# A change to a kernel

A Trainium2 kernel in raw Bass. Each change is traced through the code before it is run; then its result is given, and at the end why.

## The inputs

From the reference program:

~~~python
D_MODEL = 1024
BATCH = 1
SEQ = 512
DEPTH = 1
CHUNK = 64
N_LEFT_CHUNKS = 8
BAND = (N_LEFT_CHUNKS + 1) * CHUNK
A_HEADS = 8
A_HEAD_DIM = 64
A_WIDTH = A_HEADS * A_HEAD_DIM
REL_CLIP = 256
B_HEADS = 8
B_HEAD_DIM = 64
B_WIDTH = B_HEADS * B_HEAD_DIM
IDX_HEADS = 8
IDX_DIM = 32
TOPK_MAX = 256
Q_BLOCK = 128
ROPE_THETA = 500000.0
ROT_DIM_B = B_HEAD_DIM // 4
ROT_DIM_IDX = IDX_DIM // 4
EPS = 1e-6
NEG = -1e30
SPLIT_SIZES = (
    A_WIDTH, A_WIDTH, A_WIDTH, A_WIDTH,
    B_WIDTH, B_HEAD_DIM, B_HEAD_DIM, B_WIDTH,
    IDX_HEADS * IDX_DIM, IDX_DIM, IDX_HEADS,
    D_MODEL, D_MODEL,
)
IN_WIDTH = sum(SPLIT_SIZES)
DEPTH_2 = 2
N_MIXERS = 2
N_A_LAYERS = (DEPTH_2 + 1) // 2
N_B_LAYERS = DEPTH_2 // 2
HG_HEADS = 6
HG_KDIM = 128
HG_VDIM = 128
HG_CHUNK = 64
HG_F = HG_HEADS * HG_KDIM
HG_V = HG_HEADS * HG_VDIM
MLA_HEADS = 6
MLA_Q_LORA = 384
MLA_KV_LORA = 256
MLA_NOPE = 128
MLA_ROPE = 64
MLA_QK = MLA_NOPE + MLA_ROPE
MLA_VDIM = 128
ROPE_THETA_2 = 10000.0
MIX_W = 768
def setup_inputs(seed=0):
    out = dict(first_inputs(seed))
    for name, value in second_inputs(seed + 1).items():
        if name != "x":
            out[name + "_2"] = value
    return out
def setup_inputs(seed=0):
    import zlib
    import numpy as np
    out = dict(_drawn_inputs(seed))
    spreads = {}
    factors = {'norm_gain': 3.452,
     'b_merge': 8.0,
     'rel_bias': 5.569,
     'mix_norm_g_2': 3.402,
     'ffn_norm_g_2': 2.84,
     'mem_norm_g_2': 8.0,
     'mem_q_norm_g_2': 8.0,
     'mem_k_norm_g_2': 8.0,
     'conv_b_2': 2.913,
     'hg_lb_logits_2': 2.902,
     'hg_out_norm_g_2': 4.622,
     'mla_qa_norm_g_2': 8.0,
     'mla_kva_norm_g_2': 8.0,
     'mla_q_norm_g_2': 8.0,
     'mla_k_norm_g_2': 8.0}
    for name, (base, spread) in spreads.items():
        noise = np.random.default_rng([zlib.crc32(name.encode()), seed]).standard_normal(out[name].shape)
        drawn = base * np.exp(spread * noise) if base else spread * noise
        out[name] = __import__('jax').numpy.asarray(drawn.astype(out[name].dtype))
    for name, factor in factors.items():
        out[name] = (out[name] * factor).astype(out[name].dtype)
    return out
~~~

## The kernel

This version passes the check below. Parts that the changes do not touch are left out, as marked.

~~~python
from contextlib import ExitStack
import numpy as np
import concourse.bass as bass
from concourse import mybir
F32 = mybir.dt.float32
F32R = mybir.dt.float32r
I32 = mybir.dt.int32
I8 = mybir.dt.int8
ALU = mybir.AluOpType
ACT = mybir.ActivationFunctionType
P = 128
TOK = 512
NT = TOK // P
D = 1024
KD = D // P
# ... lines 16 to 21 left out
DH = 64
# ... lines 23 to 26 left out
HG = 6
LEVELS = [64, 32, 16, 8, 4, 2, 1]
MLH = 6
FF = 22
# ... lines 31 to 36 left out
for _name, _n in (("norm_gain", KD), ("final_gain", KD), ("mix0", KD), ("mix1", KD), ("ffn0", KD),
                  ("ffn1", KD), ("mem0", KD), ("mem1", KD), ("bm0", KD), ("bm1", KD), ("mq0", 1),
                  ("mq1", 1), ("mk0", 1), ("mk1", 1), ("lb", 3 * HG), ("onorm", 1), ("qa", 3),
                  ("kva", 2), ("qn", 2), ("kn", 2), ("inv", 1), ("eps", 3)):
    _col(_name, _n)
NCOL = sum(c for _, c in COLS.values())
class Job:
# ... lines 44 to 60 stand in the diff
        add(f"qa{k}", 1, 1, KD, "act")
    for k in range(4):
# ... lines 63 to 78 left out
    for k in range(HG):
        add(f"hf{k}", 1, 1, KD, "act")
    for k in range(HG):
        add(f"hq{k}", 1, 1, KD, "act")
# ... lines 83 to 91 stand in the diff
        for k in range(FF):
            add(f"ua{l}_{k}", 1, 1, KD, "dve")
            add(f"ub{l}_{k}", 1, 1, KD, "dve")
# ... lines 95 to 100 stand in the diff
        add(f"ckv{k}", 1, 1, KD, "act")
# ... lines 102 to 108 left out
    add("ukn0", 1, 4, 2, "act")
# ... lines 110 to 118 stand in the diff
XLB = {0: 0, 1: KD, 3: 3 * KD, 4: 4 * KD, 5: 5 * KD, 6: 6 * KD}
def plan_heads():
    plan, idx, groups = {}, 0, {}
    for group, names, parts, m, nt in (("mk", [f"mk{l}{k}" for l in range(2) for k in range(2)], 1, 2, MEM // P),
# ... lines 123 to 131 left out
                plan[name] = (len(plan), list(range(idx + parts * a, idx + parts * a + parts)))
        idx = plan[names[-1]][1][-1] + 1
    return plan, groups
HEADS, GROUPS = plan_heads()
XTB = XLB
_t1 = 6.28125
_t2 = float(np.round((2 * np.pi - _t1) * 2 ** 20) / 2 ** 20)
TURN = (_t1, _t2, float(2 * np.pi - _t1 - _t2))
HALFTURN = 3.1415925
ROUND = 12582912.0
def build(nc, stream, xt_in, memt_in, pars, convp, consts, rope_tabs, toep, masks8, resets, cz_in, pos_in, out):
    with ExitStack() as ctx:
        BASE = 16512
        KB = 1024
        def at(name, shape, kb, dt=F32):
            return nc.alloc_sbuf_tensor_at(name, shape, dt, offset=BASE + int(kb * KB))
        def bank(name):
            return ctx.enter_context(nc.psum_tensor(name, [P, TOK], F32))
        def sem(name):
            return ctx.enter_context(nc.semaphore(name))
        X = at("X", [P, KD, TOK], 0)
# ... lines 153 to 163 left out
        SB = at("SB", [P, 2, TOK], 90)
        PB = at("PB", [P, 3, TOK], 94)
        PT = at("PT", [P, 2, TOK], 100)
        SQ = at("SQ", [P, 2, TOK], 104)
        RS = at("RS", [P, TOK], 108)
        TMP = at("TMP", [P, 2, TOK], 110)
# ... lines 170 to 174 left out
        A0 = 115
# ... lines 176 to 192 left out
        ZA = at("ZA", [P, KD, TOK], A0 + 71)
# ... lines 194 to 200 left out
        MKT = [at(f"MKT{l}", [P, 2, MEM], A0 + 84 + 4 * l) for l in range(2)]
# ... lines 202 to 215 stand in the diff
        KX2 = at("KX2", [P, 3, P], A0 + 80)
# ... lines 217 to 235 left out
        SINM = at("SINM", [P, TOK], A0 + 82)
# ... lines 237 to 242 stand in the diff
        OB = bank("OB")
        RB = [TB, OB]
        RH = [RS, SB[:, 1, :]]
        SUMS_AT = {"mk": (SC[0], 0), "qm0": (TB, 0), "ho": (TB, 16), "cq": (SC[0], 0), "ckv": (SC[0], 4),
# ... lines 247 to 259 left out
        act_emptied = sem("act_emptied")
        dve_emptied = sem("dve_emptied")
# ... lines 262 to 266 left out
        hg_in = sem("hg_in")
# ... lines 268 to 306 left out
        lv_x = sem("lv_x")
        lv_w = sem("lv_w")
        lv_mm = sem("lv_mm")
        lv_cp = sem("lv_cp")
# ... lines 311 to 325 left out
        hg_silu = sem("hg_silu")
# ... lines 327 to 332 stand in the diff
                    for e in range(2):
                        r = slice(DH * e, DH * e + DH)
                        w = P * (i + 1)
                        h = 2 * p + e
                        yield dict(qk=[(QA[r, p, P * i:P * i + P], KA[r, p, 0:w])], w=w,
                                   bias=TP[:, p % 2, e, TOK - w:TOK],
                                   v=[VA[:, s, DH * h:DH * h + DH] for s in range(i + 1)],
                                   bank=OUT2[p % 2], o=OUT2[p % 2][r, P * i:P * i + P], first=(i == 0 and e == 0), last=(i == NT - 1 and e == 1),
                                   kind="a", grp=p)
        def steps_b():
            for p in range(4):
                for i in range(NT):
                    for e in range(2):
# ... lines 346 to 348 left out
                        yield dict(qk=[(QB[r, p, P * i:P * i + P], KBT[r, 0:w])], w=w,
                                   bias=CHB if i == 0 else MB[:, off:off + w],
                                   v=[VB[:, s, :] for s in range(i + 1)],
                                   bank=OUT2[p % 2], o=OUT2[p % 2][r, P * i:P * i + P], first=(i == 0 and e == 0), last=(i == NT - 1 and e == 1),
                                   kind="b", grp=p)
        def steps_m(l):
            q = QM if l == 0 else QM1
            for p in range(2):
                for i in range(NT):
                    for e in range(2):
                        r = slice(DH * e, DH * e + DH)
                        h = 2 * p + e
                        yield dict(qk=[(q[r, p, P * i:P * i + P], MKT[l][r, p, :])], w=MEM,
                                   bias=CZ[:, 0:MEM],
                                   v=[MVT[l][:, s, DH * h:DH * h + DH] for s in range(2)],
                                   bank=OB, o=OB[r, P * i:P * i + P], first=(i == 0 and e == 0), last=(i == NT - 1 and e == 1),
                                   kind=f"m{l}", grp=p)
        def steps_l():
            for h in range(MLH):
                r = slice(DH * (h % 2), DH * (h % 2) + DH)
                for i in range(NT):
                    w = P * (i + 1)
                    yield dict(qk=[(QN[:, h, P * i:P * i + P], KN[:, h, 0:w]),
# ... lines 372 to 374 left out
                               bank=OUT2[h % 2], o=OUT2[h % 2][:, P * i:P * i + P], first=(i == 0), last=(i == NT - 1),
# ... lines 376 to 389 left out
        def _(sp):
# ... lines 391 to 403 left out
            for m in range(KD):
                sp.wait_ge(dve_emptied, EMPTIED[JOBS[f"dn1{m}"].banks[0]][1])
                sp.dma_start(out[m], X[:, m, :]).then_inc(out_done, 16)
            sp.wait_ge(out_done, 16 * KD)
        @block.gpsimd
        def _(pool):
# ... lines 410 to 427 left out
            for h in range(HG):
                b = HB[:, h, :]
# ... lines 430 to 438 stand in the diff
                        ev = e.rearrange("p (n s m) -> p n s m", s=2, m=m)
                        ref = bv[:, :, 0, m - 1:m].broadcast_to([P, TOK // (2 * m), m])
                        nc.gpsimd.tensor_tensor(ev[:, :, 1, :], bv[:, :, 1, :], ref, ALU.subtract)
                        nc.gpsimd.tensor_tensor(ev[:, :, 0, :], ref, bv[:, :, 0, :], ALU.subtract).then_inc(lv_e, 1)
                    else:
                        bv = b.rearrange("p (n m) -> p n m", m=P)
                        nc.gpsimd.tensor_tensor(e.rearrange("p (n m) -> p n m", m=P),
                                                bv[:, :, P - 1:P].broadcast_to([P, NT, P]), bv, ALU.subtract).then_inc(lv_e, 1)
# ... lines 447 to 449 left out
            lows(s0 + 9, NSLAB)
        @block.tensor
# ... lines 452 to 459 stand in the diff
                    pass
            def feature_tiles(name, hi, lo, n=TOK, xready=None, inputs=None):
# ... lines 462 to 468 stand in the diff
                    if k % 8 == 0:
                        pe.wait_ge(lo_done, sl + 1)
                    if xready is not None:
# ... lines 472 to 483 left out
            def packed_tiles(name, operands):
                job = JOBS[name]
                sl = job.slabs[0]
                s = sl % SPLIT
# ... lines 488 to 494 stand in the diff
                        mm(o, WH[:, s, c], hi(k), start=(k == 0), stop=False)
                        mm(o, WH[:, s, c], lo(k), start=False, stop=False)
                        last = mm(o, WL[:, s, c], hi(k), start=False, stop=(k == job.kts - 1))
# ... lines 498 to 503 left out
            def token_tiles(name, hi, lo, n, tiles=NT, xready=None):
                job = JOBS[name]
                per = job.kts // len(job.slabs)
                for j, sl in enumerate(job.slabs):
                    pe.wait_ge(lo_done, sl + 1)
                    s = sl % SPLIT
                    for kk in range(per):
                        k = j * per + kk
                        if xready is not None:
                            pe.wait_ge(xl_done, xready + k + 1)
# ... lines 514 to 520 stand in the diff
                            last = mm(o, hi(k)[:, ts], WL[:, s, c], start=False, stop=(k == job.kts - 1))
                        if kk == per - 1:
# ... lines 523 to 539 left out
            def norm_sum(q, n=TOK):
                pe.wait_ge(acc_done, ACC[q] + (KD - 1 if q in SQB else 1))
                sum_cols(SC[0], PB[:, 0 if q in SQB else 2, 0:n], ONES[:, 0:1]).then_inc(ss_done, 1)
# ... lines 543 to 583 left out
            def emptied(name):
                return act_emptied, EMPTIED[JOBS[name].banks[-1]][1]
# ... lines 586 to 600 left out
            def head_spread(name, bank_=None):
                q = HEADS[name][0]
                pe.wait_ge(hs_bc, q + 1)
                if q >= 2 and name[:2] != "ho":
                    pe.wait_ge(hs_done, q - 1)
                group = name[:2] if name[:2] in GROUPS else name[:3] if name[:3] in GROUPS else name
                n = P * GROUPS[group][3]
                src = HB[:, int(name[2]), :] if group == "ho" else (RS, RESET)[q % 2] if group == "qm0" else RH[q % 2]
                spread(bank_ if bank_ is not None else (SC[1], OB)[q % 2], src[:, 0:n]).then_inc(hs_rb, 1)
# ... lines 610 to 614 left out
            pe.wait_ge(*emptied("vbiw"))
# ... lines 616 to 645 left out
            for k in range(KD):
                feature_job(f"za{k}", xh, xl)
                if k >= 4:
                    rotate(k, ROTB, QB[:, k - 4, :], emptied(f"qb{k - 4}"))
            pe.wait_ge(roped, 8)
# ... lines 651 to 657 stand in the diff
                    pe.wait_ge(o_out, 8)
# ... lines 659 to 697 left out
            pe.wait_ge(*emptied("hv1"))
            for h in range(HG):
                for l in range(10):
                    if h == 1 and l in (0, 1):
# ... lines 702 to 710 stand in the diff
                    pe.wait_ge(lv_w, n + 1)
# ... lines 712 to 718 stand in the diff
                        for a, (j, i) in enumerate(((0, 1), (1, 2), (2, 3))):
                            mm(o[:, P * a:P * a + P], KX[:, P * j:P * j + P], QX[:, P * i:P * i + P], start=True, stop=True)
                        last = mm(o[:, 3 * P:4 * P], KX2[:, 0, :], QX[:, 2 * P:3 * P], start=True, stop=True)
# ... lines 722 to 732 left out
                pe.wait_ge(lv_cp, n)
# ... lines 734 to 742 left out
            def head_spreads():
                pe.wait_ge(*emptied("hg5"))
                for h in range(HG):
                    if h >= 4:
# ... lines 747 to 752 stand in the diff
            attention(segments["m0"], (hs_std, HEADS["ho5"][0] + 1), head_spreads())
            def tail(l, hi, lo, ni, inputs):
# ... lines 755 to 757 left out
                norm_sum(ni)
# ... lines 759 to 765 stand in the diff
                        pe.wait_ge(lo_done, it * 4 + (s0 + j + 1))
# ... lines 767 to 773 stand in the diff
                            mm(o, WH[:, s, c], xl(k), start=False, stop=False)
                            last = mm(o, WL[:, s, c], xh(k), start=False, stop=(k == KD - 1))
# ... lines 776 to 786 stand in the diff
                            if k % 8 == 0:
# ... lines 788 to 874 left out
            pe.wait_ge(*emptied("uv1"))
# ... lines 876 to 879 left out
        def _(act):
            A = nc.scalar.activation
            split_next = [0]
            def high(n, turn=0, turns=0):
# ... lines 884 to 886 left out
                A(WH[:, n % SPLIT, :], RAW[:, n % RING, :], ACT.Copy).then_inc(hi_done, 1)
# ... lines 888 to 891 left out
            def job_ready(name):
                split_past(name)
# ... lines 894 to 900 stand in the diff
                    if k >= 3:
                        act.wait_ge(acc_done, ACC[ni] + k - 2)
                    A(SQ[:, k % 2, 0:n] if k else PB[:, 0, 0:n], src(k), ACT.Square).then_inc(sq_done, 1)
            def norm_std(ni, n=TOK):
# ... lines 905 to 907 left out
                A(NR[:, 0:n // P, 0], SC[0][:, 0:n // P], ACT.Sqrt, scale=1.0 / D, bias=col("eps")).then_inc(std_done, 1)
            def norm_high(ni, n=TOK, halves=None):
                for l, base in halves or ((0, XTB[ni]),):
                    for k in range(KD):
# ... lines 912 to 914 left out
                        A(XH[:, k, n * l:n * l + n], TMP[:, k % 2, 0:n], ACT.Copy).then_inc(xh_done, 1)
# ... lines 916 to 918 left out
            def head_square(idx, src, n=TOK):
# ... lines 920 to 925 left out
                A(square_at(idx)[:, 0:n], src, ACT.Square).then_inc(hs_sq, 1)
# ... lines 927 to 937 left out
            def attention(seg, after=None):
                n = len(seg)
                for k in range(n + 2):
                    if k >= 2:
# ... lines 942 to 946 left out
                        A(PT[:, g % 2, 0:s["w"]], TB[:, 0:s["w"]], ACT.Copy).then_inc(pt_done, 1)
# ... lines 948 to 957 left out
            for k in range(1, KD, 2):
                act.dma_start(X[:, k, :], xt_in[k]).then_inc(x_in[k], 16)
            act.dma_start(PAR[:, :], pars).then_inc(consts_in, 16)
            act.dma_start(CONST[:, :, :], consts).then_inc(consts_in, 16)
            norm_squares(0, lambda k: X[:, k, :], lambda k: act.wait_ge(x_in[k], 16))
# ... lines 963 to 966 left out
            norm_rest(0)
# ... lines 968 to 974 stand in the diff
            A(IW[:, :, :], turned[:, :, DH:DH + IDXH], ACT.Copy, scale=float(IDXH ** -0.5 * IDXD ** -0.5))
            A(VB[:, :, :], turned[:, :, 0:DH], ACT.Copy).then_inc(vb_turned, 1)
# ... lines 977 to 982 left out
            for i in range(1, NT):
                w = P * (i + 1)
                for h in range(IDXH):
# ... lines 986 to 988 left out
                    A(SB[:, n % 2, 0:w], SC[n % 2][:, 0:w], ACT.Relu).then_inc(irelu_done, 1)
# ... lines 990 to 1011 left out
            for k in range(KD):
                if k >= 2:
                    act.wait_ge(zb_used, k - 1)
                evac(f"zb{k}", SQ[:, k % 2, :], ACT.Sigmoid, bias=col("bm1", k))
                split_past(f"pab{k}")
# ... lines 1017 to 1023 stand in the diff
            split_past("o1_1")
# ... lines 1025 to 1031 left out
            def mixer_squares(*tiles):
                norm_squares(3, lambda k: X[:, k, :], lambda k: act.wait_ge(x_new, k + 1), tiles=tiles)
# ... lines 1034 to 1049 left out
            for k in range(HG):
                if k == 1:
                    for a in range(4):
                        act.wait_ge(act_emptied, EMPTIED[JOBS["mv1"].banks[1]][1])
# ... lines 1054 to 1060 stand in the diff
            for k in range(HG):
                act.wait_ge(act_emptied, EMPTIED[JOBS[f"hf{k}"].banks[0]][1])
                A(HB[:, k, :], HB[:, k, :], ACT.Ln, scale=LBC[:, 30 + k:31 + k], bias=LBC[:, 24 + k:25 + k]).then_inc(hf_ln, 1)
            for k in range(HG):
# ... lines 1065 to 1069 left out
            def head_out(h):
                act.wait_ge(ho_mm, h + 1)
                A(HQ[:, h, :], OB[:, :], ACT.Copy).then_inc(ho_out, 1)
                act.wait_ge(ho_out, h + 1)
                square(h + 2, HQ[:, h, :])
            def square(use, src):
# ... lines 1076 to 1090 stand in the diff
                    act.wait_ge(act_emptied, EMPTIED[JOBS["qm01"].banks[0]][1])
                    for k in range(2):
# ... lines 1093 to 1098 left out
                if h == 4:
                    act.wait_ge(act_emptied, EMPTIED[JOBS["hg4"].banks[0]][1])
                    A(HGT[:, 0:5, :], HGT[:, 0:5, :], ACT.Silu).then_inc(hg_silu, 1)
                    group_std("qm0", 1.0, 1)
            head_out(HG - 1)
            act.wait_ge(act_emptied, EMPTIED[JOBS["hg5"].banks[0]][1])
            A(HGT[:, 5, :], HGT[:, 5, :], ACT.Silu).then_inc(hg_silu, 1)
            group_std("ho", 1.0 / P, 0)
            attention(segments["m0"])
            def tail(l, ni):
# ... lines 1109 to 1111 left out
                s0, u0, base = ja.slabs[0], ja.banks[0], FF * l
                with act.Fori(0, FF // 2) as it:
                    for jj in range(2):
                        act.wait_ge(cv_g, it * 2 + (base + 2 * l + jj + 1))
                        for e, dst in ((0, SB), (1, PB)):
                            j = 2 * jj + e
# ... lines 1118 to 1124 stand in the diff
                s0 = JOBS[f"dn{l}0"].slabs[0]
# ... lines 1126 to 1137 left out
            act.wait_ge(act_emptied, EMPTIED[JOBS["ckv1"].banks[0]][1])
# ... lines 1139 to 1147 left out
            act.wait_ge(act_emptied, EMPTIED[JOBS["qm11"].banks[0]][1])
# ... lines 1149 to 1151 left out
            for k, t in enumerate((SINM, COSM)):
                act.wait_ge(ang_done, k + 1)
                A(t[:, :], PB[:, 2 * k, :], ACT.Sin).then_inc(sin_done, 1)
            act.wait_ge(sin_done, 2)
            def evacuated(name, t=0):
                act.wait_ge(act_emptied, EMPTIED[JOBS[name].banks[t]][1])
# ... lines 1158 to 1187 left out
        def _(dve):
            V = nc.vector
            chain = [0]
            def link(ins):
                chain[0] += 1
                ins.then_inc(dve_chain, 1)
                dve.wait_ge(dve_chain, chain[0])
# ... lines 1195 to 1205 left out
            def norm(ni, srcs, halfway=None):
# ... lines 1207 to 1214 left out
                for a in range(len(srcs) + 1):
                    if a == KD and halfway is not None:
                        halfway()
                    if a < len(srcs):
# ... lines 1219 to 1221 left out
                        V.scalar_tensor_tensor(TMP[:, a % 2, 0:n], src, gain, SC[1][:, 0:n], ALU.mult, ALU.mult).then_inc(xt_done, 1)
# ... lines 1223 to 1229 left out
            def split_out(hi, lo, src, signal=None):
                link(V.tensor_copy(hi, src))
                last = V.tensor_tensor(lo, src, hi.bitcast(F32), ALU.subtract)
# ... lines 1233 to 1236 left out
            def rope(r, x, cos, sin):
# ... lines 1238 to 1240 left out
                link(V.tensor_tensor(TMP[:, 0, :], RB[r % 2 if r < 8 else 0][:, :], sin, ALU.mult))
                link(V.tensor_tensor(x, x, cos, ALU.mult))
                V.tensor_tensor(x, x, TMP[:, 0, :], ALU.add).then_inc(roped, 1)
# ... lines 1244 to 1250 stand in the diff
                if k:
                    last = V.tensor_tensor(PB[:, 2, :], PB[:, 2, :], sq, ALU.add)
# ... lines 1253 to 1258 left out
            def head_copy(group, a, dst=None):
                g, names, m, nt = GROUPS[group]
                q = HEADS[names[a]][0]
                if dst is None:
                    dst = RH[q % 2]
# ... lines 1264 to 1269 left out
                V.tensor_copy(dst[:, 0:P * nt].rearrange("p (t n) -> p t n", n=P // m),
                              HR[:, g % 2, c, :].broadcast_to([P, w, P // m])).then_inc(hs_bc, 1)
# ... lines 1272 to 1291 left out
            def attention(seg, beside=None):
                n, leaving = len(seg), []
                for k in range(n + 4):
                    for _ in range(2 if beside is not None and k >= 2 else 0):
                        next(beside, None)
                    if k < n:
# ... lines 1298 to 1304 left out
                        V.tensor_tensor_reduce(out=SB[:, g % 2, 0:s["w"]], in0=SC[g % 2][:, 0:s["w"]], in1=s["bias"],
                                               scale=-1.0, scalar=3.0e38, op0=ALU.add, op1=ALU.min,
# ... lines 1307 to 1346 left out
            for i in range(1, NT):
                w = P * (i + 1)
                sc = MB[:, off:off + w]
                for h in range(IDXH):
                    dve.wait_ge(irelu_done, n + 1)
                    wt = IW[:, i, h:h + 1]
                    if h == 0:
                        V.tensor_scalar(sc, SB[:, n % 2, 0:w], wt, None, ALU.mult).then_inc(iacc_done, 1)
                    else:
                        dve.wait_ge(iacc_done, n)
                        V.scalar_tensor_tensor(sc, SB[:, n % 2, 0:w], wt, sc, ALU.mult, ALU.add).then_inc(iacc_done, 1)
# ... lines 1358 to 1373 left out
            dve.wait_ge(o_out, 8)
# ... lines 1375 to 1383 stand in the diff
                dve.wait_ge(zb_used, k + 1)
# ... lines 1385 to 1392 left out
            for k in range(KD):
                V.scalar_tensor_tensor(X[:, k, :], X[:, k, :], col("final_gain", k), SC[1][:, :], ALU.mult, ALU.mult).then_inc(x_new, 1)
# ... lines 1395 to 1407 left out
            dve.wait_ge(hg_in, 32)
            dve.wait_ge(lb_done, 1)
            for k in range(HG):
                dve.wait_ge(hf_ln, k + 1)
                link(V.tensor_scalar(HK[:, k, :], HK[:, k, :], LBC[:, 18 + k:19 + k], None, ALU.mult))
# ... lines 1413 to 1422 stand in the diff
                if h == HG - 1:
                    group_roots("qm0")
                    for k in range(2):
                        head_copy("qm0", k, (RS, RESET)[HEADS[f"qm0{k}"][0] % 2])
# ... lines 1427 to 1433 stand in the diff
                            dve.wait_ge(lv_mm, n - 2)
# ... lines 1435 to 1443 stand in the diff
                            dve.wait_ge(lv_mm, 10 * h)
                        eb = SQ[:, h % 2, :]
                        V.tensor_tensor(QX[:, :], q_, eb, ALU.mult).then_inc(lv_w, 1)
                        link(V.tensor_tensor(KX[:, :], k_, e, ALU.mult))
                        link(V.tensor_scalar(KX2[:, 1, :], KX[:, P:2 * P], eb[:, 3 * P - 1:3 * P], None, ALU.mult))
                        V.tensor_scalar(KX2[:, 0, :], KX[:, 0:P], eb[:, 2 * P - 1:2 * P], None, ALU.mult).then_inc(lv_w, 1)
                        dve.wait_ge(lv_w, 10 * h + 9)
                        V.tensor_scalar(KX2[:, 2, :], KX2[:, 0, :], eb[:, 3 * P - 1:3 * P], None, ALU.mult).then_inc(lv_w, 1)
                def place(l):
                    n = 10 * h + l
                    dve.wait_ge(lv_mm, n + 1)
                    if n:
                        dve.wait_ge(lv_cp, n)
                    if l == 0 and h >= 2:
                        dve.wait_ge(ho_mm, h - 1)
# ... lines 1459 to 1467 stand in the diff
                        V.tensor_copy(AX[:, a:b_, :].rearrange("p t n -> p (t n)"), s[:, 0:P * (b_ - a)]).then_inc(lv_cp, 1)
# ... lines 1469 to 1475 left out
            def head_outputs():
# ... lines 1477 to 1481 left out
                for h in range(HG):
# ... lines 1483 to 1490 left out
                    V.tensor_tensor(YL[:, h, :], TMP[:, 1, :], YH[:, h, :].bitcast(F32), ALU.subtract).then_inc(hs_done, 1)
# ... lines 1492 to 1496 left out
            def tail(l, ni, gain):
# ... lines 1498 to 1502 left out
                u0, base, c0 = ja.banks[0], FF * l, chain[0]
                d0 = EMPTIED[u0][1]
                V.drain().then_inc(cv_g, 2)
                with dve.Fori(0, FF // 2) as it:
                    for jj in range(2):
# ... lines 1508 to 1514 stand in the diff
                                                   ALU.mult, ALU.add).then_inc(dve_chain, 1)
                            dve.wait_ge(dve_chain, it * 6 + (c0 + 3 * jj + e + 1))
                            V.scalar_tensor_tensor(y[:, 2:TOK], u[:, 0:TOK - 2], w[:, 4 * e:4 * e + 1], y[:, 2:TOK],
                                                   ALU.mult, ALU.add).then_inc(dve_emptied, 1)
                        dve.wait_ge(dve_emptied, it * 4 + (d0 + 2 * jj + 1))
                        dve.wait_ge(cv_s, pair + 1)
                        V.tensor_tensor(TMP[:, jj, :], PT[:, jj, :], PB[:, jj, :], ALU.mult).then_inc(cv_g, 1)
# ... lines 1522 to 1524 left out
                        V.tensor_copy(gh, TMP[:, jj, :]).then_inc(dve_chain, 1)
                        dve.wait_ge(dve_chain, it * 6 + (c0 + 3 * jj + 3))
                        V.tensor_tensor(gl, TMP[:, jj, :], gh.bitcast(F32), ALU.subtract).then_inc(g_done, 1)
                chain[0] = c0 + 6 * (FF // 2)
                jd = JOBS[f"dn{l}0"]
                s0, u0, c1 = jd.slabs[0], jd.banks[0], chain[0] + 1
                link(V.memset(PB[:, 2, :], 0.0))
                with dve.Fori(0, KD // 4) as it:
# ... lines 1533 to 1539 stand in the diff
                            dve.wait_ge(dve_chain, it * 8 + (c1 + 2 * j + 1))
                            V.tensor_tensor(PB[:, 2, :], PB[:, 2, :], PB[:, 1, :], ALU.add).then_inc(dve_chain, 1)
# ... lines 1542 to 1552 left out
            for i, (dst, quarter) in enumerate(((PB[:, 0, :], 0.0), (PB[:, 2, :], 0.25))):
# ... lines 1554 to 1559 left out
                V.tensor_scalar(dst, dst, -HALFTURN, None, ALU.max).then_inc(ang_done, 1)
# ... lines 1561 to 1574 left out
            dve.wait_ge(act_emptied, EMPTIED[JOBS["kpe"].banks[0]][1])
# ... lines 1576 to 1616 left out
def host_layout(inputs):
# ... lines 1618 to 1726 left out
    def rope_table(head, rot):
# ... lines 1728 to 1730 left out
        c_, s_ = np.ones((P, TOK), np.float32), np.zeros((P, TOK), np.float32)
# ... lines 1732 to 1735 left out
        return c_, s_
    rope_tabs = np.stack([*rope_table(IDXD, 8), *rope_table(DH, 16)])
    c_ = np.arange(TOK)[None, :]
    at_ = 256 + np.minimum(part - c_ + TOK - P, 256)
# ... lines 1740 to 1747 stand in the diff
    memt = np.ascontiguousarray(f["mem_2"][0].T.reshape(KD, P, MEM).transpose(1, 0, 2))
    return dict(stream=stream, xt=xt, memt=memt, pars=pars, convp=convp, consts=consts, rope=rope_tabs,
                toep=toep, masks8=masks8, resets=resets, cz=cz, pos=f["positions_2"][0].astype(np.int32))
def kernel(**inputs):
# ... lines 1752 to 1755 left out
    for name, a in host_layout(inputs).items():
        a = np.ascontiguousarray(a)
        arrays[f"in_{name}_dram"] = a
        args.append(nc.dram_tensor(f"in_{name}_dram", a.shape, mybir.dt.from_np(a.dtype), kind="ExternalInput").ap())
# ... lines 1760 to 1764 left out
~~~

## The check

Each version is built for the chip and then run in the instruction-level simulator with its race detector on. The run must end, and the outputs must be finite and agree with the reference within bounds. A version can fail by a data race, a semaphore race, a deadlock, NaN or inf, wrong values, a read of memory that it has not written, or a refusal by the build. The simulator fills memory that was never written with NaN and refuses most reads of bytes that still belong to an earlier tile.

## Change 1, to the kernel above

~~~diff
--- before.py
+++ after.py
@@ -44,17 +44,25 @@
     def __init__(self, slabs, banks, kts, empties):
         self.slabs, self.banks, self.kts, self.empties = slabs, banks, kts, empties
         self.done = slabs[-1] + 1
+    def bank(self, t=0):
+        return PLACE[self.banks[t]]
 def plan_stream():
-    jobs, emptied, n, u = {}, [], 0, 0
+    jobs, emptied, place, before, n, u, at_ = {}, [], [], [], 0, 0, 0
     count = {"act": 0, "dve": 0}
-    def add(name, nslab, nbank, kts, who):
-        nonlocal n, u
+    latest = {}
+    def add(name, nslab, nbank, kts, who, among=4):
+        nonlocal n, u, at_
         jobs[name] = Job(list(range(n, n + nslab)), list(range(u, u + nbank)), kts, who)
         n += nslab
-        u += nbank
         for _ in range(nbank):
             count[who] += 1
             emptied.append((who, count[who]))
+            b = at_ % among
+            at_ = b + 1
+            place.append(b)
+            before.append(latest.get(b))
+            latest[b] = u
+            u += 1
     for k in ("vbiw", "iq0", "iq1", "ik", "kb"):
         add(k, 1, 1, KD, "act")
     for k in range(4):
@@ -83,9 +91,10 @@
     for k in range(2):
         add(f"hv{k}", 4, NT, KD, "act")
     for k in range(2):
-        add(f"qm0{k}", 1, 1, KD, "act")
+        add(f"qm0{k}", 1, 1, KD, "act", 2)
     for k in range(HG):
-        add(f"hg{k}", 1, 1, KD, "act")
+        add(f"hg{k}", 1, 1, KD, "act", 2)
+    at_ = 0
     def ffn(l):
         for k in range(KD):
             add(f"wo{l}{k}", 1, 1, KD, "dve")
@@ -95,6 +104,7 @@
         for k in range(KD):
             add(f"dn{l}{k}", 3, 1, FF, "dve")
     ffn(0)
+    assert at_ % 4 == 0
     for k in range(3):
         add(f"cq{k}", 1, 1, KD, "act")
     for k in range(2):
@@ -110,9 +120,10 @@
     add("ukn1", 1, 2, 2, "act")
     for k in range(2):
         add(f"uv{k}", 1, NT, 2, "act")
+    at_ = 0
     ffn(1)
-    return jobs, emptied, n
-JOBS, EMPTIED, NSLAB = plan_stream()
+    return jobs, emptied, place, before, n
+JOBS, EMPTIED, PLACE, BEFORE, NSLAB = plan_stream()
 NSLAB = -(-(NSLAB + SPLIT) // RING) * RING
 SQB = {0: 0, 1: KD, 3: 2 * KD}
 ACC = {0: 0, 1: KD - 1, 2: 2 * (KD - 1), 3: 2 * KD - 1, 4: 3 * KD - 2, 5: 3 * KD - 1, 6: 3 * KD}
@@ -202,14 +213,14 @@
         MVT = [at(f"MVT{l}", [P, 2, MEM], A0 + 86 + 4 * l) for l in range(2)]
         YH = at("YH", [P, KD, TOK], A0 + 0, F32R)
         YL = at("YL", [P, KD, TOK], A0 + 16, F32R)
-        HK = at("HK", [P, HG, TOK], A0 + 0)
-        HB = at("HB", [P, HG, TOK], A0 + 16)
-        HQ = at("HQ", [P, HG, TOK], A0 + 32)
+        HB = at("HB", [P, HG, TOK], A0 + 0)
+        HKQ = at("HKQ", [P, 2 * HG, TOK], A0 + 20)
+        HK, HQ = HKQ[:, 0:HG, :], HKQ[:, HG:2 * HG, :]
         HV = at("HV", [P, NT, HG * P], A0 + 44)
         HGT = at("HGT", [P, HG, TOK], A0 + 56)
         QM = at("QM", [P, 2, TOK], A0 + 68)
-        MSK = at("MSK", [P, 8, P], A0 + 72, I8)
-        MSKI = at("MSKI", [P, 8, P], A0 + 76, I32)
+        MSK = at("MSK", [P, 7 * DH + P], A0 + 72, I8)
+        MSKI = at("MSKI", [P, 7 * DH + P], A0 + 76, I32)
         AX = at("AX", [P, 6, P], A0 + 73)
         QX = at("QX", [P, TOK], A0 + 76)
         KX = at("KX", [P, TOK], A0 + 78)
@@ -237,6 +248,9 @@
         POSI = at("POSI", [P, TOK], A0 + 84, I32)
         KPR = at("KPR", [P, TOK], A0 + 60)
         HALF = [slice(0, DH), slice(DH, P)]
+        def keys_and_queries(h, m):
+            return bass.AP(tensor=HKQ[:, h, :].tensor, offset=TOK * h,
+                           ap=[[2 * HG * TOK, P], [2 * m, TOK // (2 * m)], [HG * TOK + m, 2], [1, m]])
         DB = [bank(f"DB{i}") for i in range(4)]
         SC = [bank(f"SC{i}") for i in range(2)]
         TB = bank("TB")
@@ -327,6 +341,7 @@
         reset_ready = sem("reset_ready")
         out_done = sem("out_done")
         OUT2 = (OB, DB[3])
+        EX = (DB[2], DB[3])
         def steps_a():
             for p in range(4):
                 for i in range(NT):
@@ -430,9 +445,9 @@
                 for l in range(8):
                     e = SB[:, l % 2, :]
                     if l >= 2:
-                        pool.wait_ge(lv_w, 10 * h + l - 1)
+                        pool.wait_ge(lv_x, 9 * h + l - 1)
                     elif h:
-                        pool.wait_ge(lv_w, 10 * h - 3 * (l == 0))
+                        pool.wait_ge(lv_x, 9 * h - 2 * (l == 0))
                     if l < 7:
                         m = LEVELS[l]
                         bv = b.rearrange("p (n s m) -> p n s m", s=2, m=m)
@@ -452,8 +467,8 @@
         def _(pe):
             mm = nc.tensor.matmul
             def wait_empty(u):
-                if u >= 4:
-                    who, c = EMPTIED[u - 4]
+                if BEFORE[u] is not None:
+                    who, c = EMPTIED[BEFORE[u]]
                     pe.wait_ge(act_emptied if who == "act" else dve_emptied, c)
             def feature_job(*args, **kw):
                 for _ in feature_tiles(*args, **kw):
@@ -462,7 +477,7 @@
                 job = JOBS[name]
                 u = job.banks[0]
                 wait_empty(u)
-                o = DB[u % 4][:, 0:n]
+                o = DB[job.bank()][:, 0:n]
                 for k in range(job.kts):
                     sl = job.slabs[k // 8]
                     s, c = sl % SPLIT, slice(P * (k % 8), P * (k % 8) + P)
@@ -488,7 +503,7 @@
                 pe.wait_ge(lo_done, sl + 1)
                 for a, (hi, lo) in enumerate(operands):
                     wait_empty(job.banks[a])
-                    o = DB[job.banks[a] % 4][:, :]
+                    o = DB[job.bank(a)][:, :]
                     for k in range(job.kts):
                         i = a * job.kts + k
                         c = slice(P * i, P * i + P)
@@ -514,7 +529,7 @@
                         for t in range(tiles):
                             if k == 0:
                                 wait_empty(job.banks[t])
-                            o = DB[job.banks[t] % 4][:, 0:n]
+                            o = DB[job.bank(t)][:, 0:n]
                             c, ts = slice(n * kk, n * kk + n), slice(P * t, P * t + P)
                             mm(o, hi(k)[:, ts], WH[:, s, c], start=(k == 0), stop=False)
                             mm(o, lo(k)[:, ts], WH[:, s, c], start=False, stop=False)
@@ -651,7 +666,7 @@
             pe.wait_ge(irelu_done, n)
             pe.wait_ge(*emptied("va"))
             attention(segments["ab"], bank_free=emptied("za7"))
-            assert JOBS["zb0"].banks[0] % 4 != 3
+            assert JOBS["zb0"].bank() != 3
             for k in range(KD):
                 feature_job(f"zb{k}", xh, xl)
                 if k == 0:
@@ -702,9 +717,6 @@
                         head_sum("qm0", l)
                     elif h >= 2 and l == 2:
                         head_sum("ho", h - 2)
-                    if h == HG - 1 and l in (4, 5):
-                        pe.wait_ge(*emptied("hg4"))
-                        head_spread(f"qm0{l - 4}", DB[(JOBS["hg5"].banks[0] + l - 3) % 4])
                     if n >= 2:
                         pe.wait_ge(lv_cp, n - 1)
                     o = SC[n % 2]
@@ -712,7 +724,8 @@
                     for t in range(NT):
                         c = slice(P * t, P * t + P)
                         if l < 7:
-                            last = mm(o[:, c], PB[:, n % 3, c], PB[:, n % 3, c], start=True, stop=True)
+                            later = PB[:, n % 3, c].rearrange("p (n s m) -> p n s m", s=2, m=LEVELS[l])[:, :, 1, :]
+                            last = mm(o[:, DH * t:DH * t + DH], PB[:, n % 3, c], later, start=True, stop=True)
                         elif l == 7:
                             last = mm(o[:, c], HK[:, h, c], HQ[:, h, c], start=True, stop=True)
                     if l == 8:
@@ -747,6 +760,8 @@
                         pe.wait_ge(hs_done, HEADS[f"ho{h - 4}"][0] + 1)
                     head_spread(f"ho{h}", DB[h % 4])
                     yield
+            for k in range(2):
+                head_spread(f"qm0{k}", EX[k])
             head_sum("ho", HG - 2)
             head_sum("ho", HG - 1)
             pe.wait_ge(hs_done, HEADS["qm01"][0] + 1)
@@ -759,7 +774,7 @@
                 norm_spread(ni)
                 ja = JOBS[f"ua{l}_0"]
                 s0, u0 = ja.slabs[0], ja.banks[0]
-                d0 = EMPTIED[u0 - 4][1]
+                d0 = EMPTIED[BEFORE[u0]][1]
                 with pe.Fori(0, FF // 2) as it:
                     for j in range(4):
                         pe.wait_ge(dve_emptied, it * 4 + (d0 + j))
@@ -767,7 +782,7 @@
                         s = (s0 + j) % SPLIT
                         for k in range(KD):
                             c = slice(P * k, P * k + P)
-                            o = DB[(u0 + j) % 4][:, :]
+                            o = DB[j][:, :]
                             if j == 0:
                                 pe.wait_ge(xl_done, XLB[ni] + k + 1)
                             mm(o, WH[:, s, c], xh(k), start=(k == 0), stop=False)
@@ -776,11 +791,11 @@
                         last.then_inc(slab_used, 1)
                 jd = JOBS[f"dn{l}0"]
                 s0, u0 = jd.slabs[0], jd.banks[0]
-                d0 = EMPTIED[u0 - 4][1]
+                d0 = EMPTIED[BEFORE[u0]][1]
                 with pe.Fori(0, KD // 4) as it:
                     for j in range(4):
                         pe.wait_ge(dve_emptied, it * 4 + (d0 + j))
-                        o = DB[(u0 + j) % 4][:, :]
+                        o = DB[j][:, :]
                         for k in range(FF):
                             sl = s0 + 3 * j + k // 8
                             s, c = sl % SPLIT, slice(P * (k % 8), P * (k % 8) + P)
@@ -894,7 +909,7 @@
                 act.wait_ge(slab_used, JOBS[name].done)
             def evac(name, dst, func=ACT.Copy, t=0, width=TOK, **kw):
                 job_ready(name)
-                A(dst, DB[JOBS[name].banks[t] % 4][:, 0:width], func, **kw).then_inc(act_emptied, 1)
+                A(dst, DB[JOBS[name].bank(t)][:, 0:width], func, **kw).then_inc(act_emptied, 1)
             def norm_squares(ni, src, ready, n=TOK, tiles=range(KD)):
                 for k in tiles:
                     ready(k)
@@ -968,7 +983,7 @@
             act.wait_ge(lb_e, 1)
             A(LBC[:, 0:18], LBC[:, 0:18], ACT.Exp).then_inc(lb_e, 1)
             job_ready("vbiw")
-            A(SQ[0:72, 1, :], DB[JOBS["vbiw"].banks[0] % 4][0:72, :], ACT.Copy).then_inc(act_emptied, 1)
+            A(SQ[0:72, 1, :], DB[JOBS["vbiw"].bank()][0:72, :], ACT.Copy).then_inc(act_emptied, 1)
             evac("iq0", IQ[:, 0, :])
             act.wait_ge(vb_turned, 1)
             turned = TB[:, :].rearrange("p (t n) -> p t n", n=P)
@@ -1017,7 +1032,7 @@
             act.wait_ge(arena_free, 1)
             act.dma_start(MRAW[:, :, :], memt_in).then_inc(mem_in, 16)
             act.wait_ge(zb_used, KD)
-            act.dma_start(MSKI[:, :, :], masks8).then_inc(hg_in, 16)
+            act.dma_start(MSKI[:, :], masks8).then_inc(hg_in, 16)
             act.dma_start(RESET[:, :], resets).then_inc(hg_in, 16)
             act.wait_ge(mem_in, 16)
             split_past("o1_0")
@@ -1054,7 +1069,7 @@
                         head_square(HEADS[f"mk{a // 2}{a % 2}"][1][0], MKT[a // 2][:, a % 2, :], MEM)
                     group_std("mk", 1.0 / DH, 0)
                 job_ready(f"hf{k}")
-                b = DB[JOBS[f"hf{k}"].banks[0] % 4]
+                b = DB[JOBS[f"hf{k}"].bank()]
                 A(HB[:, k, :], b[:, :], ACT.Sigmoid)
                 A(HK[:, k, :], b[:, :], ACT.Sigmoid, scale=-1.0).then_inc(act_emptied, 1)
             act.wait_ge(lb_done, 1)
@@ -1076,15 +1091,21 @@
                 if use >= 2:
                     act.wait_ge(hs_ss, sq0 + use - 1)
                 A(TMP[:, use % 2, :], src, ACT.Square).then_inc(hs_sq, 1)
+            act.wait_ge(act_emptied, EMPTIED[JOBS["hv1"].banks[-1]][1])
             for h in range(HG):
                 for l in range(7):
                     act.wait_ge(lv_e, 8 * h + l + 1)
-                    A(SB[:, l % 2, :], SB[:, l % 2, :], ACT.Exp).then_inc(lv_x, 1)
+                    if l >= 2:
+                        act.wait_ge(lv_w, 10 * h + l - 1)
+                    elif h:
+                        act.wait_ge(lv_w, 10 * h - 3 + 2 * l)
+                    A(EX[l % 2][:, :], SB[:, l % 2, :], ACT.Exp).then_inc(lv_x, 1)
                 if h >= 2:
                     act.wait_ge(lv_w, 10 * (h - 1))
                 act.wait_ge(lv_e, 8 * h + 8)
                 A(SQ[:, h % 2, :], HB[:, h, :], ACT.Exp).then_inc(lv_x, 1)
-                A(SB[:, 1, :], SB[:, 1, :], ACT.Exp).then_inc(lv_x, 1)
+                act.wait_ge(lv_w, 10 * h + 6)
+                A(EX[1][:, :], SB[:, 1, :], ACT.Exp).then_inc(lv_x, 1)
                 if h == 0:
                     for k in range(2):
                         evac(f"qm0{k}", QM[:, k, :])
@@ -1118,7 +1139,7 @@
                             w = CW[:, l, bass.ds(it * 2 + jj, 1), :].rearrange("p o c -> p (o c)")
                             high(s0 + j + SPLIT, it, 4)
                             act.wait_ge(slab_used, it * 4 + (s0 + j + 1))
-                            A(dst[:, jj, :], DB[(u0 + j) % 4][:, :], ACT.Identity, scale=w[:, 4 * e + 2:4 * e + 3],
+                            A(dst[:, jj, :], DB[j][:, :], ACT.Identity, scale=w[:, 4 * e + 2:4 * e + 3],
                               bias=w[:, 4 * e + 3:4 * e + 4]).then_inc(cv_i, 1)
                         act.wait_ge(dve_emptied, it * 4 + (EMPTIED[u0 + 2 * jj][1]))
                         A(PT[:, jj, :], SB[:, jj, :], ACT.Silu).then_inc(cv_s, 1)
@@ -1244,7 +1265,7 @@
             def add_to_x(name, k):
                 j = JOBS[name]
                 dve.wait_ge(slab_used, j.done)
-                V.tensor_tensor(X[:, k, :], X[:, k, :], DB[j.banks[0] % 4][:, :], ALU.add).then_inc(dve_emptied, 1)
+                V.tensor_tensor(X[:, k, :], X[:, k, :], DB[j.bank()][:, :], ALU.add).then_inc(dve_emptied, 1)
                 dve.wait_ge(dve_emptied, EMPTIED[j.banks[0]][1])
                 sq = PB[:, 2, :] if k == 0 else PB[:, 1, :]
                 link(V.tensor_tensor(sq, X[:, k, :], X[:, k, :], ALU.mult))
@@ -1375,9 +1396,9 @@
             for k in range(KD):
                 j = JOBS[f"pab{k}"]
                 dve.wait_ge(slab_used, j.done)
-                V.tensor_tensor(TMP[:, 0, :], DB[j.banks[0] % 4][:, :], ZA[:, k, :], ALU.mult).then_inc(dve_emptied, 1)
+                V.tensor_tensor(TMP[:, 0, :], DB[j.bank()][:, :], ZA[:, k, :], ALU.mult).then_inc(dve_emptied, 1)
                 dve.wait_ge(act_emptied, EMPTIED[JOBS[f"zb{k}"].banks[0]][1])
-                V.tensor_tensor(TMP[:, 1, :], DB[j.banks[1] % 4][:, :], SQ[:, k % 2, :], ALU.mult).then_inc(dve_emptied, 1)
+                V.tensor_tensor(TMP[:, 1, :], DB[j.bank(1)][:, :], SQ[:, k % 2, :], ALU.mult).then_inc(dve_emptied, 1)
                 dve.wait_ge(dve_emptied, EMPTIED[j.banks[1]][1])
                 link(V.tensor_tensor(TMP[:, 0, :], TMP[:, 0, :], TMP[:, 1, :], ALU.add))
                 split_out(MH[:, k, :], ML[:, k, :], TMP[:, 0, :], zb_used)
@@ -1413,10 +1434,10 @@
                 link(V.tensor_tensor_scan(HB[:, k, :], RESET[:, :], HB[:, k, :], 0.0, ALU.mult, ALU.add))
             V.drain().then_inc(decays_ready, 1)
             link(V.memset(PT[:, :, :], 0.0))
-            link(V.tensor_copy(MSK[:, :, :], MSKI[:, :, :]))
+            link(V.tensor_copy(MSK[:, :], MSKI[:, :]))
             dve.wait_ge(act_emptied, EMPTIED[JOBS["hq5"].banks[0]][1])
             def query_norm(k):
-                r = DB[(JOBS["hg5"].banks[0] + k + 1) % 4][:, :]
+                r = EX[k][:, :]
                 dve.wait_ge(hs_rb, HEADS[f"qm0{k}"][0] + 1)
                 V.scalar_tensor_tensor(QM[:, k, :], QM[:, k, :], col("mq0"), r, ALU.mult, ALU.mult).then_inc(hs_done, 1)
             for h in range(HG):
@@ -1427,7 +1448,7 @@
                 b, q_, k_ = HB[:, h, :], HQ[:, h, :], HK[:, h, :]
                 def weigh(l):
                     n = 10 * h + l
-                    e = SB[:, l % 2, :]
+                    e = EX[l % 2][:, :]
                     if l < 7:
                         dve.wait_ge(lv_x, 9 * h + l + 1)
                         if n >= 3:
@@ -1435,9 +1456,7 @@
                         m = LEVELS[l]
                         def v(a):
                             return a.rearrange("p (n s m) -> p n s m", s=2, m=m)
-                        o = v(PB[:, n % 3, :])
-                        V.tensor_tensor(o[:, :, 1, :], v(q_)[:, :, 1, :], v(e)[:, :, 1, :], ALU.mult)
-                        V.tensor_tensor(o[:, :, 0, :], v(k_)[:, :, 0, :], v(e)[:, :, 0, :], ALU.mult).then_inc(lv_w, 1)
+                        V.tensor_tensor(v(PB[:, n % 3, :]), keys_and_queries(h, m), v(e), ALU.mult).then_inc(lv_w, 1)
                     else:
                         dve.wait_ge(lv_x, 9 * h + 9)
                         if h:
@@ -1459,9 +1478,15 @@
                     if l == 8 and h:
                         dve.wait_ge(ho_mm, h)
                     s = SC[n % 2]
-                    if l < 8:
+                    if l < 7:
+                        m = LEVELS[l]
+                        V.copy_predicated(PT[:, h % 2, :].rearrange("p (t n s m) -> p t n s m", t=NT, s=2, m=m)[:, :, :, 1, :],
+                                          MSK[:, DH * l:DH * l + DH].rearrange("p (t n m) -> p t n m", t=1, m=m
+                                                                               ).broadcast_to([P, NT, DH // m, m]),
+                                          s[:, 0:DH * NT].rearrange("p (t n m) -> p t n m", t=NT, m=m)).then_inc(lv_cp, 1)
+                    elif l == 7:
                         V.copy_predicated(PT[:, h % 2, :].rearrange("p (t n) -> p t n", t=NT),
-                                          MSK[:, l:l + 1, :].broadcast_to([P, NT, P]),
+                                          MSK[:, DH * 7:].rearrange("p (t n) -> p t n", t=1).broadcast_to([P, NT, P]),
                                           s[:, :].rearrange("p (t n) -> p t n", t=NT)).then_inc(lv_cp, 1)
                     else:
                         a, b_ = (0, 4) if l == 8 else (4, 6)
@@ -1508,7 +1533,7 @@
                         pair = it * 2 + (base + jj)
                         for e, dst in ((0, SB), (1, PB)):
                             j = 2 * jj + e
-                            y, u = dst[:, jj, :], DB[(u0 + j) % 4]
+                            y, u = dst[:, jj, :], DB[j]
                             w = CW[:, l, bass.ds(it * 2 + jj, 1), :].rearrange("p o c -> p (o c)")
                             dve.wait_ge(cv_i, it * 4 + (2 * base + j + 1))
                             V.scalar_tensor_tensor(y[:, 1:TOK], u[:, 0:TOK - 1], w[:, 4 * e + 1:4 * e + 2], y[:, 1:TOK],
@@ -1533,7 +1558,7 @@
                     for j in range(4):
                         dve.wait_ge(slab_used, it * 12 + (s0 + 3 * j + 3))
                         x = X[:, bass.ds(it * 4 + j, 1), :].rearrange("p o n -> p (o n)")
-                        V.tensor_tensor(x, x, DB[(u0 + j) % 4][:, :], ALU.add).then_inc(dve_emptied, 1)
+                        V.tensor_tensor(x, x, DB[j][:, :], ALU.add).then_inc(dve_emptied, 1)
                         if l == 0:
                             dve.wait_ge(dve_emptied, it * 4 + EMPTIED[u0 + j][1])
                             V.tensor_tensor(PB[:, 1, :], x, x, ALU.mult).then_inc(dve_chain, 1)
@@ -1740,8 +1765,8 @@
     toep = f["rel_bias"][0][:, at_].reshape(4, 2, P, TOK).transpose(0, 2, 1, 3).copy()
     toep[:, :CHUNK, :, TOK - CHUNK:] = NEG
     s_, t_ = part, free
-    levels = [(s_ // (2 * m) == t_ // (2 * m)) & (s_ // m % 2 == 0) & (t_ // m % 2 == 1) for m in LEVELS]
-    masks8 = np.stack(levels + [s_ == t_], 1).astype(np.int32)
+    levels = [((s_ // (2 * m) == t_ // (2 * m)) & (s_ // m % 2 == 0))[:, np.arange(P) // m % 2 == 1] for m in LEVELS]
+    masks8 = np.concatenate(levels + [s_ == t_], 1).astype(np.int32)
     resets = np.tile((np.arange(TOK) % P != 0).astype(np.float32), (P, 1))
     cz = np.where(c_ - (TOK - P) <= part, np.float32(0), np.float32(NEG)).astype(np.float32)
     xt = np.ascontiguousarray(f["x"][0].T).reshape(KD, P, TOK)
~~~

### Trace

1. Hunks in order.
- `plan_stream` gains `among`, `place`, `before`; qm0 and hg use two banks; `at_ = 0` before each `ffn`.
- HB and HK move; MSK and MSKI shrink to 576 columns.
- `keys_and_queries` is a hand-built pattern; `EX = (DB[2], DB[3])`.
- Pool waits on `lv_x`; `wait_empty` uses BEFORE; bank indices become `bank()` or `j`.
- The PE qm0 spreads move after the level loop. Level matmuls emit 64 columns per token tile.
- ACT writes Exp into EX with new `lv_w` waits. DVE reads EX, issues one multiply per level, and places half masks.
- The host builds compact masks.

2. Bank plan. With `at_ = 0`, eight wo jobs take banks 0,1,2,3,0,1,2,3 and leave `at_ = 4`. The first ua takes 4 % 4 = 0, and ua0, ub0, ua1, ub1 are j = 0..3, so `DB[j]` is right. The 44 ua/ub jobs and 8 dn jobs are multiples of 4, so `assert at_ % 4 == 0` holds. `BEFORE[u0]` for ua0 is wo4, four uses earlier, so `d0` keeps its value. Where `at_` jumps, `latest` still names the previous user of the same bank. That closes the reuse waits for planned jobs.

3. SBUF addresses. HB is 6 x 2 KiB at A0+0..12. HKQ is 24 KiB at A0+20..44: HK 20..32, HQ 32..44. HV starts at 44, so nothing meets. Could YH at A0+0 destroy HB, the source of the ho spreads? YH row h covers exactly HB row h. Its value is formed from the spread of that row, which PE has read by then. YL rows 0..7 span 16..32 and meet only HK, dead after the level loop. HQ stays outside both. MSK is 576 B below AX at 73; MSKI is 2304 B at 76.

4. The hand-built pattern. For h=5, m=64 it starts at 2560; s=1 adds 3072+64, which lands in HQ row 5 at the later half. The last element is 2560+3072+511 = 6143, the final element of a 6144-element row. For m=1 it is [2,256],[3073,2],[1,1]. The partition step 6144 is one row, as the Trainium skill's SBUF page requires. Half s=0 yields key times e and s=1 yields query times e, matching the two removed instructions. The input e is the only PSUM input, so the PSUM page's one-input limit is met.

5. Pool slots SB. At h=0, l=2 the wait is `lv_x` 1: the Exp of level 0 has read SB[0]. At l=7 it is 9h+6, the Exp of level 5. At h=1, l=0 it is 7, level 6 of head 0; at l=1 it is 9, the Exp of level 7. Each wait covers the last reader of that slot. DVE no longer reads SB there.

6. ACT slots EX. For l=2 the wait is `lv_w` 10h+1, weigh(0) done. For level 7 it is 10h+6, weigh(5) done. At h=1, l=0 it is 7: weigh(6), last reader of EX[0]. At h=1, l=1 it is 9: the KX multiply is linked before the ninth increment. At h=5 the values are 47 and 49. DVE reads one bank while ACT writes the other; a same-bank pair is always separated by `lv_x` or `lv_w`. Before head 0 ACT waits for the last hv1 evacuation, and later qm0/hg jobs take banks 0 and 1 only. No collision follows.

7. Do the new waits form a cycle? At h=0, Exp level 5 needs `lv_w` 4, hence weigh(3), which waits `lv_mm` 1. PE level 0 needs only weigh(0). weigh(5) waits `lv_mm` 3, which PE can supply. ACT evacuates qm00 and qm01 after these Exps. With two banks, hg0 must wait for qm00. If PE issued hg0 before about level 3 of head 0 it would block. The PE lines scheduling those jobs are left out, so this remains a residual risk. For later heads, hg k waits on hg k-2.

8. Level matmul and place. `later` for m=1 takes columns 1,3,..,127, 64 of them; for m=64 columns 64..127. The output for t=3 is 192..255, inside one bank. The predicate copy reads s[:,0:256] as [P,4,64/m,m], writes the s=1 half of PT in the same order, and broadcasts the mask over t. The host slice keeps columns with t//m odd, 64 each: 7*64+128 = 576. Dropped columns had a zero mask before, so PT is unchanged in value. Every operand has three free dimensions. Level 7 uses the last 128 mask columns. The rank of `later` (three) differs from the output (two), with equal element counts; no printed line forbids it.

9. The moved spreads. PE's last level waits `lv_w` 60, so all EX reads are over before the spreads write DB[2] and DB[3]. `query_norm` waits `hs_rb` and reads the same EX[k]. PE waits `hs_done` for qm01 before the ho spreads, so DB[2], DB[3] are not overwritten early. Could DVE call `query_norm` inside head 5? Then DVE would wait for a spread that PE issues only after `lv_cp` values DVE still owes, a cycle. The call site is in lines left out. Nothing printed puts it in the loop, and a call after the loop is consistent with everything shown.

10. Weighing. Addresses, masks and slot counts close with numbers. The riskiest new access is ACT's Exp into DB[3] at level 1 of the next head, closed by `act.wait_ge(lv_w, 10 * h - 3 + 2 * l)`. Two possible hangs hinge on unseen lines: where hg0 is issued and where `query_norm` is called. The printed lines support a passing run, with a hang as the leading alternative.

Verdict before the run: it passes the check (chance of passing: 71 in 100).

### Result

The version passed the check. It also gave the right result on a Trainium2 chip.

## Why change 1 passed

A near version read memory that it had not written, or went out of bounds:

~~~text
RuntimeError: Attempt to read data for sbuf tensor HKQ_108 (id: 65) accessed memory that's potentially conflicting with
  - HK_102 (line 159, 
~~~

From that version to this one:

~~~diff
--- before.py
+++ after.py
@@ -145,5 +145,4 @@
     return plan, groups
 HEADS, GROUPS = plan_heads()
-HKQ_STEP = 32 * 1024 // 4
 XTB = XLB
 _t1 = 6.28125
@@ -215,11 +214,10 @@
         YH = at("YH", [P, KD, TOK], A0 + 0, F32R)
         YL = at("YL", [P, KD, TOK], A0 + 16, F32R)
-        HK = at("HK", [P, HG, TOK], A0 + 0)
-        HB = at("HB", [P, HG, TOK], A0 + 16)
-        HQ = at("HQ", [P, HG, TOK], A0 + 32)
+        HB = at("HB", [P, HG, TOK], A0 + 0)
+        HKQ = at("HKQ", [P, 2 * HG, TOK], A0 + 20)
+        HK, HQ = HKQ[:, 0:HG, :], HKQ[:, HG:2 * HG, :]
         HV = at("HV", [P, NT, HG * P], A0 + 44)
         HGT = at("HGT", [P, HG, TOK], A0 + 56)
         QM = at("QM", [P, 2, TOK], A0 + 68)
-        HKQ = at("HKQ", [P, 2, HKQ_STEP], A0 + 0)
         MSK = at("MSK", [P, 7 * DH + P], A0 + 72, I8)
         MSKI = at("MSKI", [P, 7 * DH + P], A0 + 76, I32)
@@ -252,6 +250,6 @@
         HALF = [slice(0, DH), slice(DH, P)]
         def keys_and_queries(h, m):
-            return bass.AP(tensor=HKQ[:, 0, :].tensor, offset=TOK * h,
-                           ap=[[2 * HKQ_STEP, P], [2 * m, TOK // (2 * m)], [HKQ_STEP + m, 2], [1, m]])
+            return bass.AP(tensor=HKQ[:, h, :].tensor, offset=TOK * h,
+                           ap=[[2 * HG * TOK, P], [2 * m, TOK // (2 * m)], [HG * TOK + m, 2], [1, m]])
         DB = [bank(f"DB{i}") for i in range(4)]
         SC = [bank(f"SC{i}") for i in range(2)]
~~~

The merged multiply reads keys and queries through one hand-built pattern, `keys_and_queries`. It could most easily have broken over which tensor owns those bytes. `HK, HQ = HKQ[:, 0:HG, :], HKQ[:, HG:2 * HG, :]` makes every write to HK or HQ a write to HKQ, the tensor that the pattern names.

The near version allocated HK and HQ separately and laid a third tensor, `at("HKQ", [P, 2, HKQ_STEP], A0 + 0)`, over the same addresses. The addresses were meant to match, but its message refuses a read of HKQ_108 as potentially conflicting with HK_102. The rule, that in the simulator most reads of bytes must go through the tensor that holds them, comes from the message and the check's description.

The new pattern also stays inside one row, as the SBUF page asks: for h=5, m=64 the last element is 2560 + 384 + 3136 + 63 = 6143 of 6144, with partition step 2 * 6 * 512 = 6144.

The Exp results in PSUM are guarded as well. `act.wait_ge(lv_w, 10 * h - 3 + 2 * l)` gives 7 and 9 at h=1, past the last reads of EX[0] and EX[1]. Only `v(e)` is in PSUM, so the multiply keeps to one PSUM input.

The trace in hindsight. Steps 3 and 4 carry the forecast on the new layout and the pattern bounds, and steps 5 and 6 on slot reuse; their counts hold when redone. None of them asks under which tensor name the bytes of HKQ are written, the point on which the near version failed, so that risk was passed over rather than closed.

Step 7 left open where PE issues hg0, and step 9 where DVE calls `query_norm`. Both rest on left-out lines, and the run settles both: there is no hang. Step 3's claim that PE has read each HB row before YH replaces it also rests partly on left-out lines. Step 8's doubt about a rank-three moving operand against a rank-two output is settled too: the build accepts it.

To carry over. When a change reads two buffers through one hand-built pattern, check that both are slices of the tensor the pattern names, besides checking that its last element and partition step fit that tensor's row.
